# A change to a kernel

A Trainium2 kernel in raw Bass for eight cores. Each change is traced through the code before it is run; then its result is given, and at the end why.

## The inputs

From the reference program:

~~~python
D_MODEL = 2048
BATCH = 1
SEQ = 16384
DEPTH = 1
DEC_BATCH = 16
DEC_SEQ = 64
D_A = D_MODEL // 2
D_B = D_MODEL - D_A
CONV_A_W = 3
CONV_B_W = 31
D_IN = 3 * D_A + 2 * D_B
D_FF = 5632
EPS = 1e-6
def setup_inputs(seed: int = 0) -> dict:
    key = jax.random.key(seed)
    ks = jax.random.split(key, 20)
    f32 = jnp.float32
    nrm = lambda k, shape, scale: jax.random.normal(k, shape, f32) * scale
    gain = lambda k, shape: 1.0 + 0.01 * jax.random.normal(k, shape, f32)
    return {
        "x_prompt": nrm(ks[0], (BATCH, SEQ, D_MODEL), 1.0),
        "x_sample": nrm(ks[1], (DEC_BATCH, DEC_SEQ, D_MODEL), 1.0),
        "state_conv_a": nrm(ks[2], (DEPTH, DEC_BATCH, CONV_A_W - 1, D_A), 1.0),
        "state_conv_b": nrm(ks[3], (DEPTH, DEC_BATCH, CONV_B_W - 1, D_B), 1.0),
        "ffn1_norm": gain(ks[4], (DEPTH, D_MODEL)),
        "ffn1_w_gate": nrm(ks[5], (DEPTH, D_MODEL, D_FF), D_MODEL ** -0.5),
        "ffn1_w_up": nrm(ks[6], (DEPTH, D_MODEL, D_FF), D_MODEL ** -0.5),
        "ffn1_w_down": nrm(ks[7], (DEPTH, D_FF, D_MODEL), D_FF ** -0.5),
        "mix_norm": gain(ks[8], (DEPTH, D_MODEL)),
        "w_in": nrm(ks[9], (DEPTH, D_MODEL, D_IN), D_MODEL ** -0.5),
        "conv_a_w": nrm(ks[10], (DEPTH, CONV_A_W, D_A), CONV_A_W ** -0.5),
        "conv_b_w": nrm(ks[11], (DEPTH, CONV_B_W, D_B), CONV_B_W ** -0.5),
        "conv_b_bias": nrm(ks[12], (DEPTH, D_B), 0.01),
        "conv_b_ln_g": gain(ks[13], (DEPTH, D_B)),
        "conv_b_ln_b": nrm(ks[14], (DEPTH, D_B), 0.01),
        "w_out": nrm(ks[15], (DEPTH, D_A + D_B, D_MODEL), (D_A + D_B) ** -0.5),
        "ffn2_norm": gain(ks[16], (DEPTH, D_MODEL)),
        "ffn2_w_gate": nrm(ks[17], (DEPTH, D_MODEL, D_FF), D_MODEL ** -0.5),
        "ffn2_w_up": nrm(ks[18], (DEPTH, D_MODEL, D_FF), D_MODEL ** -0.5),
        "ffn2_w_down": nrm(ks[19], (DEPTH, D_FF, D_MODEL), D_FF ** -0.5),
        "final_norm": gain(jax.random.fold_in(key, 99), (D_MODEL,)),
    }
~~~

## The kernel

This version passes the check below. Parts that the changes do not touch are left out, as marked.

~~~python
import contextlib
import numpy as np
import concourse.bass as bass
import concourse.mybir as mybir
from concourse.bass_utils import run_bass_kernel_spmd
F32 = mybir.dt.float32
BF16 = mybir.dt.bfloat16
AF = mybir.ActivationFunctionType
ALU = mybir.AluOpType
P = 128
NCORES = 8
NPASS = 3
HALO = 32
SMP = 64
SA = 2
SB = 30
WA = 3
WB = 31
EPS = 1e-6
# ... lines 20 to 26 stand in the diff
        self.step, self.n, self.value, self.handle = step, 0, {}, None
    def up(self, *key):
        self.n += self.step
        assert self.value.setdefault(key, self.n) == self.n, key
        return self.handle, self.step
    def at(self, *key):
        return self.handle, self.value.get(key, 1) if self.handle is None else self.value[key]
    def end(self):
        return self.handle, max(self.value.values(), default=1)
# ... lines 36 to 40 left out
def build_program(D, FF, G, T):
    KC = D // P
    FC = FF // P
    NG = FC // G
    DA = D // 2
    CA = DA // P
    NCW = WA + WB + 3
    HN = T // 2
# ... lines 49 to 51 left out
    xin = dt("xin", [NPASS, P, KC, T], F32, kind="ExternalInput").ap()
    wgu = [dt(f"wgu{f}", [FC, 2, P, KC * P], F32, kind="ExternalInput").ap() for f in (1, 2)]
    wdn = [dt(f"wdn{f}", [NG * KC, P, G * P], F32, kind="ExternalInput").ap() for f in (1, 2)]
# ... lines 55 to 60 left out
    y_d = dt("y", [NPASS, P, KC, T], F32, kind="ExternalOutput").ap()
# ... lines 62 to 64 left out
    ym_d = dt("ym", [NPASS, P, KC, T], BF16, kind="Internal").ap()
    EXB = 3 * SB + T
    EXA = 3 * SA + T
    es = contextlib.ExitStack()
    sb = lambda name, shape, d: es.enter_context(nc.sbuf_tensor(name, shape, d))
    x = sb("x", [P, KC, T], F32)
    h = sb("h", [P, KC, T], BF16)
    ym = sb("ymix", [P, KC, T], BF16)
    actb = sb("actb", [P, G, T], BF16)
    w1 = sb("w1", [P, NW1, KC * P], BF16)
    w2 = sb("w2", [P, NW2, G * P], BF16)
    rows = sb("rows", [P, CA + 3, EXB], F32)
    exa = sb("exa", [P, EXA], F32)
    tmp = sb("tmp", [P, 4, HN], F32)
    sqt = sb("sqt", [P, 2, HN], F32)
    acc = sb("acc", [P, T], F32)
    rstd = sb("rstd", [P, T], F32)
    yst = sb("yst", [P, 2, T], BF16)
    nw = sb("nws", [P, 4, KC], F32)
# ... lines 84 to 86 left out
    sta = sb("sta", [P, CA, SA], F32)
    sinb = sb("sinb", [P, CA, 2, SB], F32)
    sina = sb("sina", [P, CA, 2, SA], F32)
    osta = sb("osta", [P, CA, 3, SA], F32)
    bank = [es.enter_context(nc.psum_tensor(f"bank{i}", [P, 512], F32)) for i in range(NBANK)]
# ... lines 92 to 98 stand in the diff
    nw_in = Sig(16)
    x_first = [Sig(16) for _ in range(KC)]
    x_in = [Sig(16) for _ in range(KC)]
    x_pre = [Sig(16) for _ in range(CA + 4)]
    x_out = [Sig(16) for _ in range(KC)]
    y_first = [Sig(16) for _ in range(KC)]
    ym_in = [Sig(16) for _ in range(4)]
# ... lines 106 to 112 stand in the diff
        for i, s in enumerate(many):
            sigs[f"{name}{i}"] = s
    bank_of = {}
    w1_last, w2_last = {}, {}
    own2 = [HALO if p == 0 else 0 for p in range(NPASS)]
    half1 = [(0, HN), (HN, HN)]
    def half2(p):
        ln = (T - own2[p]) // 2
        return [(own2[p], ln), (own2[p] + ln, ln)]
    norms = []
    for p in range(NPASS):
        norms += [("n1", p), ("n2", p)]
    for p in range(NPASS):
        norms += [("n3", p), ("nf", p)]
    gain = {"n1": 0, "n2": 1, "n3": 2, "nf": 3}
    def cols(nid, n):
        return half1[n] if nid[0] in ("n1", "n2") else half2(nid[1])[n]
# ... lines 130 to 135 left out
    def sq_order(nid):
        if nid == ("n1", 0):
            return [(d, n) for n in range(2) for d in range(KC)]
        if nid[0] == "n1":
            return [(d, n) for d in range(KC) for n in range(2)]
        if nid[0] == "n3":
            return out_order()
        return tail_order(KC, NW2)
    def tail_order(count, tail):
        out = [(d, n) for d in range(count - tail) for n in range(2)]
# ... lines 146 to 157 stand in the diff
        if p < NPASS - 1:
            segs = [(0, T, "zero" if p == 0 else "carry")]
        else:
            segs = [(0, T - 2 * SMP, "carry"), (T - 2 * SMP, SMP, "in0"), (T - SMP, SMP, "in1")]
        out, eo = [], 0
        for s0, ln, kd in segs:
# ... lines 164 to 179 stand in the diff
        return 6 if j >= J_TAP else 0
    def taps_down(q, g):
        return 0 if g > 1 else 2 if q < NPASS - 1 else 1
    def norm_tile(q):
        t = 2 * sum(sum(taps_mixer(q, c, 0)) for c in range(CA))
        for j in range(FC):
# ... lines 186 to 188 left out
            if (j + 1) % G == 0:
                t += KC * taps_down(q, j // G)
    J_LN = [norm_tile(q) for q in range(NPASS)]
    assert max(J_LN) + 9 + CA - 1 < FC and all((j + 6) % G for j in J_LN)
    def prog_pe(e):
        user = [None] * NBANK
        count = {"group": 0, "w1": 0, "w2": 0}
        def take(key, freed_by, freed_at):
            i = count["group"] % NBANK
            count["group"] += 1
            if user[i]:
                e.wait_ge(*user[i][0].at(*user[i][1]))
# ... lines 201 to 211 stand in the diff
                e.wait_ge(*w1_in[i % NW1].at(i))
            return lambda k: w1[:, i % NW1, k * P:(k + 1) * P]
        def w2_tile(i, first):
            if first:
                e.wait_ge(*w2_in[i % NW2].at(i))
            return lambda k: w2[:, i % NW2, k * P:(k + 1) * P]
        def norm_sum(nid, n):
            n0, nl = cols(nid, n)
            ps = take(("ones", nid, n), act, ("sd", nid, n))
            e.wait_ge(*dve.at("acc", nid, KC - 1, n))
            e.matmul(ps[:, 0:nl], lhsT=ones[:], rhs=acc[:, n0:n0 + nl], start=True, stop=True).then_inc(*mm.up("ones", nid, n))
        def ln_sum(q, n):
            n0, nl = half1[n]
            for name, src in (("lsum", lsum), ("lsq", lsq)):
                ps = take((name, q, n), dve, ("lmean", q, n) if name == "lsum" else ("lvar", q, n))
                e.wait_ge(*dve.at(name, q, CA - 1))
                e.matmul(ps[:, 0:nl], lhsT=ones[:], rhs=src[:, n0:n0 + nl], start=True, stop=True).then_inc(*mm.up(name, q, n))
        def ffn(p, f, q, nid_end):
            halves = half1 if f == 0 else half2(p)
# ... lines 231 to 239 stand in the diff
                        lhs = w1_tile(i, n == 0)
# ... lines 241 to 247 stand in the diff
                        if s == 0 and j == 0:
                            if nid == ("n1", 0):
                                norm_sum(nid, n)
                            elif f == 1 and n == 0:
                                norm_sum(nid, 1)
                    if q is not None and n == 1 and j == J_LN[q] + 5:
                        ln_sum(q, 0)
                        ln_sum(q, 1)
                v0 = count["w2"]
                for i, (d, n) in enumerate(down_order(g)):
                    n0, nl = halves[n]
                    ps = take(("down", p, f, g, d, n), dve, ("down", p, f, g, d, n))
                    lhs = w2_tile(v0 + d, n == 0)
# ... lines 261 to 267 stand in the diff
        def mixer(p):
            w0 = count["w1"]
            for c in range(CA):
                for n, (n0, nl) in enumerate(half1):
                    by_g, by_C = ((dve, "gr"), (dve, "cr")) if c == 0 else ((act, "sig"), (act, "cc"))
                    for s, (name, (by, at)) in enumerate((("u", (dve, "glu")), ("g", by_g), ("C", by_C),
                                                          ("v", (dve, "cv")), ("b", (dve, "ya")))):
                        i = w0 + 5 * c + s
                        ps = take((name, p, c, n), by, (at, p, c, n))
                        lhs = w1_tile(i, n == 0)
                        step = None
                        if s == 0 and c == 0:
# ... lines 280 to 290 stand in the diff
        def outp(p):
            w0 = count["w1"]
            for i, (d, n) in enumerate(out_order()):
                n0, nl = half2(p)[n]
                ps = take(("out", p, d, n), dve, ("out", p, d, n))
                lhs = w1_tile(w0 + d, n == 0)
                step = (lambda k: ym_in[k // 4].at(p)) if d == 0 and n == 0 else None
                group(("out", p, d, n), ps, n0, nl, lhs, ym, KC, step)
                w1_last[w0 + d] = ("out", p, d, n)
                if i == 0 and p:
                    norm_sum(("nf", p - 1), 1)
                if i == 2 * (KC - TAIL_O) + TAIL_O + 1:
                    norm_sum(("n3", p), 0)
            count["w1"] += KC
        e.wait_ge(*dve.at("ones"))
        for p in range(NPASS):
            ffn(p, 0, p - 1 if p else None, ("n2", p))
            mixer(p)
        for p in range(NPASS):
            outp(p)
            ffn(p, 1, NPASS - 1 if p == 0 else None, ("nf", p))
        norm_sum(("nf", NPASS - 1), 1)
    def act_square(e, nid, d, n):
        n0, nl = cols(nid, n)
        if nid[0] == "n1":
            e.wait_ge(*(x_in if nid[1] or n else x_first)[d].at("n1", nid[1]))
        elif nid[0] == "n3":
            e.wait_ge(*dve.at("out", nid[1], d, n))
        else:
            e.wait_ge(*dve.at("down", nid[1], 0 if nid[0] == "n2" else 1, NG - 1, d, n))
        if d == 0:
            if norm_before(nid):
                e.wait_ge(*mm.at("ones", norm_before(nid), 1))
# ... lines 324 to 330 left out
    def act_raw(e, nid, d, n):
        n0, nl = cols(nid, n)
        p = nid[1]
        if nid == ("n1", 0):
            e.wait_ge(*nw_in.end())
        elif nid[0] == "n1":
            e.wait_ge(*mm.at("b", p - 1, CA - 1, n))
        elif nid[0] == "n2":
            e.wait_ge(*mm.at("up", p, 0, FC - 1, 1))
        else:
            e.wait_ge(*(mm.at("up", p - 1, 1, FC - 1, 1) if p else mm.at("b", NPASS - 1, CA - 1, 1)))
        e.activation(out=h[:, d, n0:n0 + nl], in_=x[:, d, n0:n0 + nl], func=AF.Identity,
                     scale=nw[:, gain[nid[0]], d:d + 1]).then_inc(*act.up("raw", nid, d, n))
    def act_root(e, nid, n):
        n0, nl = cols(nid, n)
        prev = norm_before(nid)
        if prev:
            e.wait_ge(*dve.at("y" if prev[0] == "nf" else "h", prev, KC - 1, 1))
        e.wait_ge(*mm.at("ones", nid, n))
        e.activation(out=rstd[:, n0:n0 + nl], in_=bank[bank_of[("ones", nid, n)]][:, 0:nl], func=AF.Ln,
                     scale=1.0 / D, bias=EPS).then_inc(*act.up("sd", nid, n))
        e.wait_ge(*act.at("sd", nid, n))
# ... lines 353 to 372 stand in the diff
                    e.wait_ge(*mm.at("gate", p, f, j, n))
                    e.wait_ge(*dve.at("act", p, f, *before[k - 4]))
                    src = bank[bank_of[("gate", p, f, j, n)]][:, 0:nl]
                before.append((j, n))
                e.activation(out=tmp[:, k % 4, 0:nl], in_=src, func=AF.Silu).then_inc(*act.up("silu", p, f, j, n))
                k += 1
                if q is not None:
                    act_ln(e, q, j, n)
            if g == NG - 1:
                for i, (d, n) in enumerate(down_order(g)):
# ... lines 383 to 389 stand in the diff
        if 0 <= c < CA:
            e.wait_ge(*all_taps(q))
            if c >= 3:
# ... lines 393 to 395 left out
        if j == J_LN[q] + 7:
# ... lines 397 to 402 left out
            e.activation(out=lsq[:, n0:n0 + nl], in_=lt0[:, n0:n0 + nl], func=AF.Exp,
                         scale=-0.5).then_inc(*act.up("lrs", q, n))
        c = j - (J_LN[q] + 9)
        if 0 <= c < CA and n == 1:
            e.wait_ge(*dve.at("lcv", q, c))
            e.wait_ge(*(ym_out[c % 2].at(q, c - 2, 1) if c >= 2 else ym_out[c % 2].at(q, CA - 2 + c, 0)))
            e.activation(out=yst[:, c % 2, :], in_=cvo[c], func=AF.Silu, scale=cw[:, c, WA + WB + 1:WA + WB + 2],
                         bias=cw[:, c, WA + WB + 2:WA + WB + 3]).then_inc(*act.up("yb", q, c))
    def act_mixer(e, p):
        act_root(e, ("n2", p), 1)
        for c in range(CA):
            for n, (n0, nl) in enumerate(half1):
                last = c == CA - 1 and n == 1 and p + 1 < NPASS
                if last:
                    for d in range(KC // 2):
                        act_raw(e, ("n1", p + 1), d, 0)
                if c == 0:
                    e.wait_ge(*dve.at("gr", p, c, n))
                    src = tmp[:, n, 0:nl]
                else:
                    e.wait_ge(*mm.at("g", p, c, n))
                    e.wait_ge(*dve.at("glu", p, c - 1, n))
                    src = bank[bank_of[("g", p, c, n)]][:, 0:nl]
                e.activation(out=tmp[:, n, 0:nl], in_=src, func=AF.Sigmoid).then_inc(*act.up("sig", p, c, n))
                if last:
                    for d in range(KC // 2, KC):
                        act_raw(e, ("n1", p + 1), d, 0)
# ... lines 430 to 442 stand in the diff
            for d in range(KC):
                act_raw(e, ("n1", p + 1), d, 1)
    def next_chunks(c, n):
        d = (2 * (c - 5) + n) * KC // 4
        return range(d, d + KC // 4)
    def prog_act(e):
        for d in range(KC):
            act_square(e, ("n1", 0), d, 0)
            act_raw(e, ("n1", 0), d, 0)
        act_root(e, ("n1", 0), 0)
        for p in range(NPASS):
            act_ffn(e, p, 0, p - 1 if p else None, ("n2", p))
            act_mixer(e, p)
        for p in range(NPASS):
            for i, (d, n) in enumerate(out_order()):
                act_square(e, ("n3", p), d, n)
                act_raw(e, ("n3", p), d, n)
                if i == 2 * (KC - TAIL_O) + TAIL_O + 1:
# ... lines 461 to 467 stand in the diff
        if d > 0:
            k = sq_no(nid, d, n)
            if d > 1:
                e.wait_ge(*dve.at("acc", nid, d - 1, n))
            e.tensor_tensor(out=acc[:, n0:n0 + nl], in0=acc[:, n0:n0 + nl], in1=sqt[:, k % 2, 0:nl],
                            op=ALU.add).then_inc(*dve.up("acc", nid, d, n))
            dve.value[("sqadd", k)] = dve.value[("acc", nid, d, n)]
# ... lines 475 to 481 stand in the diff
                                   op0=ALU.mult, op1=ALU.mult).then_inc(*dve.up("h", nid, d, n))
    def dve_times(e, what, out, in0, in1):
        e.tensor_tensor(out=out, in0=in0, in1=in1, op=ALU.mult).then_inc(*dve.up(*what))
        e.wait_ge(*dve.at(*what))
    def dve_down(e, p, f, g, d, n):
        n0, nl = (half1 if f == 0 else half2(p))[n]
        xs = x[:, d, n0:n0 + nl]
        e.wait_ge(*mm.at("down", p, f, g, d, n))
        if g > 0:
            e.wait_ge(*dve.at("down", p, f, g - 1, d, n))
        e.scalar_tensor_tensor(out=xs, in0=bank[bank_of[("down", p, f, g, d, n)]][:, 0:nl], scalar=0.5, in1=xs,
                               op0=ALU.mult, op1=ALU.add).then_inc(*dve.up("down", p, f, g, d, n))
    def taps(e, q, done, count):
        last = q == NPASS - 1
        for t in range(done["taps"], min(done["taps"] + count, TAPS)):
            done["taps"] += 1
            c, k = divmod(t, WB)
            if last:
                ln, e1 = T - 2 * SMP, SB + T - 2 * SMP
                parts = [(rows[:, c, k:k + ln], cvo[c][:, 0:ln]),
                         (rows[:, c, e1:e1 + 2 * (SB + SMP)].rearrange("p (s w) -> p s w", w=SB + SMP)[:, :, k:k + SMP],
                          cvo[c][:, ln:T].rearrange("p (s w) -> p s w", w=SMP))]
            else:
                parts = [(rows[:, c, k:k + T], cvo[c])]
            for i, (src, dst) in enumerate(parts):
                if k == 0:
                    e.wait_ge(*dve.at("past", q, c))
                    e.wait_ge(*dve.at("glu", q, c, 1))
                    if i == 0 and c > 0:
                        e.wait_ge(*dve.at("tap", q, c - 1, WB - 1, len(parts) - 1))
                        if last:
                            e.wait_ge(*ob_out[c - 1].end())
                        else:
                            e.wait_ge(*dve.at("keep", q, c - 1))
                    e.tensor_scalar(out=dst, in0=src, scalar1=cw[:, c, WA:WA + 1], scalar2=cw[:, c, WA + WB:WA + WB + 1],
                                    op0=ALU.mult, op1=ALU.add).then_inc(*dve.up("tap", q, c, k, i))
# ... lines 518 to 523 left out
    def dve_ln(e, q, done, j, n):
        taps(e, q, done, taps_tile(q, j) // 2)
        if j == J_LN[q]:
            if n == 0 and q == NPASS - 1:
                e.wait_ge(*ob_out[CA - 1].end())
# ... lines 529 to 540 left out
        if j == J_LN[q] + 6:
            n0, nl = half1[n]
            e.wait_ge(*mm.at("lsum", q, n))
            e.wait_ge(*mm.at("lsum", q, 1))
            e.tensor_scalar(out=lsum[:, n0:n0 + nl], in0=bank[bank_of[("lsum", q, n)]][:, 0:nl], scalar1=1.0 / DA,
                            scalar2=None, op0=ALU.mult).then_inc(*dve.up("lmean", q, n))
            e.wait_ge(*dve.at("lmean", q, n))
            e.tensor_tensor(out=lt0[:, n0:n0 + nl], in0=lsum[:, n0:n0 + nl], in1=lsum[:, n0:n0 + nl],
                            op=ALU.mult).then_inc(*dve.up("lmsq", q, n))
            e.wait_ge(*dve.at("lmsq", q, n))
            e.wait_ge(*mm.at("lsq", q, n))
            e.scalar_tensor_tensor(out=lt1[:, n0:n0 + nl], in0=bank[bank_of[("lsq", q, n)]][:, 0:nl], scalar=1.0 / DA,
                                   in1=lt0[:, n0:n0 + nl], op0=ALU.mult, op1=ALU.subtract).then_inc(*dve.up("lvar", q, n))
        c = j - (J_LN[q] + 9)
        if 0 <= c < CA and n == 0:
            e.wait_ge(*act.at("lrs", q, 1))
            e.tensor_tensor(out=cvo[c], in0=cvo[c], in1=lsum, op=ALU.subtract).then_inc(*dve.up("lc", q, c))
            e.wait_ge(*dve.at("lc", q, c))
            e.tensor_tensor(out=cvo[c], in0=cvo[c], in1=lsq, op=ALU.mult).then_inc(*dve.up("lcv", q, c))
    def dve_ffn(e, p, f, q, done, nid_end):
        halves = half1 if f == 0 else half2(p)
# ... lines 562 to 578 stand in the diff
                    if k >= 4:
                        e.wait_ge(*dve.at("act", p, f, *before[k - 4]))
                    elif f == 0 and p > 0 or f == 1 and p == 0:
                        e.wait_ge(*dve.at("ya", p - 1 if f == 0 else NPASS - 1, CA - 1, 1))
                    elif f == 1:
                        e.wait_ge(*dve.at("act", p - 1, 1, FC - 1, 1))
# ... lines 585 to 591 stand in the diff
                                in1=bank[bank_of[("up", p, f, j, n)]][:, 0:nl], op=ALU.mult).then_inc(*dve.up("act", p, f, j, n))
                before.append((j, n))
                k += 1
                if q is not None:
                    dve_ln(e, q, done, j, n)
            for i, (d, n) in enumerate(down_order(g)):
                dve_down(e, p, f, g, d, n)
                if g < NG - 1:
                    if q is not None and (taps_down(q, g) == 2 or n == 1):
                        taps(e, q, done, min(taps_down(q, g), 1))
                    continue
# ... lines 603 to 616 stand in the diff
    def dve_mixer(e, p, done):
        segb, sega = segments(p, SB), segments(p, SA)
        done["taps"] = 0
        for c in range(CA):
# ... lines 621 to 623 left out
            for i, (s0, ln, kd, eo) in enumerate(segb):
# ... lines 625 to 632 left out
            for i, (s0, ln, kd, eo) in enumerate(sega):
                dst = exa[:, eo:eo + SA]
                if kd == "zero":
                    t = e.memset(dst, 0.0)
                else:
                    t = e.tensor_copy(out=dst, in_=sta[:, c, :] if kd == "carry" else sina[:, c, int(kd[-1]), :])
# ... lines 639 to 645 stand in the diff
                    e.wait_ge(*act.at("rstd", ("n2", p), n))
                    e.wait_ge(*dve.at("act", p, 0, FC - 1, 1))
                    e.wait_ge(*mm.at("g", p, c, n))
                    e.tensor_tensor(out=t0, in0=bank[bank_of[("g", p, c, n)]][:, 0:nl], in1=r,
                                    op=ALU.mult).then_inc(*dve.up("gr", p, c, n))
                e.wait_ge(*act.at("sig", p, c, n))
                if c == 0:
                    dve_times(e, ("sr", p, n), t0, t0, r)
                pcs = pieces(n, segb)
                for i, (bo, ln, tc, sg) in enumerate(pcs):
                    ec = sg[3] + SB + (tc - sg[0])
                    t = e.tensor_tensor(out=rows[:, c, ec:ec + ln], in0=bank[bank_of[("u", p, c, n)]][:, bo:bo + ln],
                                        in1=tmp[:, n, bo:bo + ln], op=ALU.mult)
                t.then_inc(*dve.up("glu", p, c, n))
# ... lines 660 to 671 stand in the diff
                                        in1=tmp[:, 2 + n, bo:bo + ln], op=ALU.mult)
# ... lines 673 to 678 stand in the diff
                        o = tmp[:, 2 + n, bo:bo + ln]
                        if k == 0:
                            t = e.tensor_scalar(out=o, in0=exa[:, ec:ec + ln], scalar1=cw[:, c, 0:1], scalar2=None,
                                                op0=ALU.mult)
                        else:
                            t = e.scalar_tensor_tensor(out=o, in0=exa[:, ec:ec + ln], scalar=cw[:, c, k:k + 1], in1=o,
                                                       op0=ALU.mult, op1=ALU.add)
# ... lines 686 to 700 stand in the diff
                        for m in range(2):
                            dve_add(e, ("n1", p + 1), d, m)
            e.wait_ge(*dve.at("glu", p, c, 1))
            if p < NPASS - 1:
                e.tensor_copy(out=stb[:, c, :], in_=rows[:, c, T:T + SB])
                e.tensor_copy(out=sta[:, c, :], in_=exa[:, T:T + SA]).then_inc(*dve.up("keep", p, c))
            else:
                for i, (s0, ln, kd, eo) in enumerate(sega):
                    t = e.tensor_copy(out=osta[:, c, i, :], in_=exa[:, eo + ln:eo + ln + SA])
                t.then_inc(*dve.up("keep", p, c))
    def prog_dve(e):
        done = {"taps": 0}
        e.memset(ones[:], 1.0).then_inc(*dve.up("ones"))
        for d in range(KC):
            dve_add(e, ("n1", 0), d, 0)
        e.wait_ge(*nw_in.end())
        for p in range(NPASS):
            dve_ffn(e, p, 0, p - 1 if p else None, done, ("n2", p))
            if p == 0:
                e.wait_ge(*cst.end())
            dve_mixer(e, p, done)
        for p in range(NPASS):
            order = out_order()
            for i, (d, n) in enumerate(order):
                n0, nl = half2(p)[n]
                e.wait_ge(*mm.at("out", p, d, n))
                before = x[:, d, n0:n0 + nl]
                if p == 0 or d >= len(pre):
                    e.wait_ge(*x_in[d].at("x1", p))
                else:
                    before = pre[d][:, n0:n0 + nl]
                    e.wait_ge(*x_pre[d].at(p))
                    e.wait_ge(*y_first[d].at(p - 1))
                    if n == 1:
                        e.wait_ge(*x_out[d].at("y", p - 1))
                e.tensor_tensor(out=x[:, d, n0:n0 + nl], in0=bank[bank_of[("out", p, d, n)]][:, 0:nl],
                                in1=before, op=ALU.add).then_inc(*dve.up("out", p, d, n))
                if i >= 1:
                    dve_add(e, ("n3", p), *order[i - 1])
            dve_add(e, ("n3", p), *order[-1])
            dve_ffn(e, p, 1, NPASS - 1 if p == 0 else None, done, ("nf", p))
            dve_out(e, ("nf", p), 0, KC, 1)
    def prog_pool(e):
        count = {"w1": 0, "w2": 0}
        def load1(src):
            i = count["w1"]
            count["w1"] += 1
            if i >= NW1:
                e.wait_ge(*mm.at(*w1_last[i - NW1]))
            e.dma_start(out=w1[:, i % NW1, :], in_=src).then_inc(*w1_in[i % NW1].up(i))
        def load2(src):
            i = count["w2"]
            count["w2"] += 1
            if i >= NW2:
                e.wait_ge(*mm.at(*w2_last[i - NW2]))
            e.dma_start(out=w2[:, i % NW2, :], in_=src).then_inc(*w2_in[i % NW2].up(i))
        def ffn(f, loaded=0):
            for g in range(NG):
                for i in range(max(2 * g * G, loaded), 2 * (g + 1) * G):
                    load1(wgu[f][i // 2, i % 2])
                for d in range(KC):
                    load2(wdn[f][g * KC + d])
        for i in range(2):
# ... lines 764 to 777 stand in the diff
            e.dma_start(out=x[:, d, 0:HN], in_=xin[0, :, d, 0:HN]).then_inc(*x_first[d].up("n1", 0))
        for d in range(KC):
            e.dma_start(out=x[:, d, HN:T], in_=xin[0, :, d, HN:T]).then_inc(*x_in[d].up("n1", 0))
        e.dma_start(out=cw[:].rearrange("p c k -> p (c k)"), in_=cw_d).then_inc(*cst.up(1))
        e.dma_start(out=sinb[:].rearrange("p c s k -> p (c s k)"), in_=sb_d).then_inc(*cst.up(2))
        e.dma_start(out=sina[:].rearrange("p c s k -> p (c s k)"), in_=sa_d).then_inc(*cst.up(3))
        for p in range(NPASS):
            if p:
                store_yb(e, p - 1)
            for d in range(KC):
                e.wait_ge(*dve.at("down", p, 0, NG - 1, d, 1))
                e.dma_start(out=x1_d[p, :, d, :], in_=x[:, d, :]).then_inc(*x_out[d].up("x1", p))
            for c in range(CA):
                if 1 <= c <= 4:
                    for d in range(4 * c - 4, 4 * c):
                        e.wait_ge(*dve.at("h", ("n2", p), d, 1))
                        e.wait_ge(*x_out[d].at("x1", p))
                        if p + 1 < NPASS:
                            e.dma_start(out=x[:, d, :], in_=xin[p + 1, :, d, :]).then_inc(*x_in[d].up("n1", p + 1))
                        else:
                            e.dma_start(out=x[:, d, :], in_=x1_d[0, :, d, :]).then_inc(*x_in[d].up("x1", 0))
                if p == NPASS - 1 and c == 4:
                    load_ym(e, 0)
                if p == NPASS - 1:
                    e.wait_ge(*dve.at("glu", p, c, 1))
                    for i, (s0, ln, kd, eo) in enumerate(segments(p, SB)):
# ... lines 804 to 810 stand in the diff
        for p in range(NPASS):
            if p == 0:
                store_yb(e, NPASS - 1)
            if p + 1 < NPASS:
                load_ym(e, p + 1)
            if p + 1 < NPASS:
                for d in range(len(pre)):
                    if p == 0:
                        e.wait_ge(*act.at("yb", NPASS - 1, CA - 1))
                        e.wait_ge(*dve.at("lcv", NPASS - 1, CA - 1))
                    else:
                        e.wait_ge(*dve.at("out", p, d, 1))
# ... lines 823 to 829 stand in the diff
                for d in range(len(pre), KC):
                    e.wait_ge(*y_first[d].at(p))
                    e.wait_ge(*x_out[d].at("y", p))
                    e.dma_start(out=x[:, d, :], in_=x1_d[p + 1, :, d, :]).then_inc(*x_in[d].up("x1", p + 1))
        for d in range(KC):
            e.wait_ge(*x_out[d].end())
            e.wait_ge(*y_first[d].end())
        for s in range(CA):
            e.wait_ge(*ob_out[s].end())
        e.wait_ge(*oa_out.end())
# ... lines 840 to 853 stand in the diff
        s.n, s.handle = 0, es.enter_context(nc.semaphore(name))
    with es:
        with nc.Block() as block:
            @block.tensor
            def _(e):
                prog_pe(e)
            @block.scalar
            def _(e):
                prog_act(e)
            @block.vector
            def _(e):
                prog_dve(e)
            @block.gpsimd
            def _(e):
                prog_pool(e)
            @block.sync
            def _(e):
                prog_sp(e)
    return nc
def prep_inputs(inp, G):
    f = lambda a: np.ascontiguousarray(np.asarray(a, dtype=np.float32))
    xp = f(inp["x_prompt"])[0]
    xs = f(inp["x_sample"])
    SEQ, D = xp.shape
    KC = D // P
    DA = D // 2
    CA = DA // P
    FC = inp["ffn1_w_gate"].shape[-1] // P
    NG = FC // G
    PT = SEQ // NCORES
    T = (HALO + PT + 2 * SMP) // NPASS
# ... lines 885 to 925 left out
    CA = DA // P
# ... lines 927 to 943 left out
def kernel(**inputs):
    D = inputs["x_prompt"].shape[-1]
    FF = inputs["ffn1_w_gate"].shape[-1]
    G = pick_group(FF // P)
# ... lines 948 to 951 left out
~~~

## The check

Each version is built for the chip and then run in the instruction-level simulator with its race detector on. The run must end, and the outputs must be finite and agree with the reference within bounds. A version can fail by a data race, a semaphore race, a deadlock, NaN or inf, wrong values, a read of memory that it has not written, or a refusal by the build. The simulator fills memory that was never written with NaN and refuses most reads of bytes that still belong to an earlier tile.

## Change 1, to the kernel above

~~~diff
--- before.py
+++ after.py
@@ -20,7 +20,6 @@
 NW1 = 6
 NW2 = 5
 NBANK = 8
-LEAD = 3
 TAIL_O = 4
 class Sig:
     def __init__(self, step=1):
@@ -92,7 +91,7 @@
     cvo = [rows[:, (c - 1) % (CA + 1), 0:T] for c in range(CA)]
     pre = [rows[:, d, 0:T] for d in range(CA + 3)] + [exa[:, 0:T]]
     lsum, lsq, lt0, lt1 = rows[:, CA - 1, 0:T], rows[:, CA + 1, 0:T], rows[:, CA + 2, 0:T], exa[:, 0:T]
-    mm, act, dve = Sig(), Sig(), Sig()
+    mm, act, dve, pool = Sig(), Sig(), Sig(), Sig()
     w1_in = [Sig(16) for _ in range(NW1)]
     w2_in = [Sig(16) for _ in range(NW2)]
     cst = Sig(16)
@@ -106,7 +105,7 @@
     ym_out = [Sig(16) for _ in range(2)]
     ob_out = [Sig(16) for _ in range(CA)]
     oa_out = Sig(16)
-    sigs = {"mm": mm, "act": act, "dve": dve, "cst": cst, "nw_in": nw_in, "oa_out": oa_out}
+    sigs = {"mm": mm, "act": act, "dve": dve, "pool": pool, "cst": cst, "nw_in": nw_in, "oa_out": oa_out}
     for name, many in (("w1_in", w1_in), ("w2_in", w2_in), ("x_first", x_first), ("x_in", x_in),
                        ("x_pre", x_pre), ("x_out", x_out), ("y_first", y_first), ("ym_in", ym_in),
                        ("ym_out", ym_out), ("ob_out", ob_out)):
@@ -146,12 +145,17 @@
         return out + [(d, n) for n in range(2) for d in range(count - tail, count)]
     def lead_order(j0, count):
         return [(j, n) for n in range(2) for j in range(j0, j0 + count)]
-    def ffn_order(g):
+    def lead(nid):
+        return 2 if nid == ("n1", 0) else 3
+    def ffn_order(nid, g):
         if g == 0:
-            return lead_order(0, LEAD) + lead_order(LEAD, 2) + [(j, n) for j in range(LEAD + 2, G) for n in range(2)]
+            m = lead(nid)
+            return lead_order(0, m) + lead_order(m, 2) + [(j, n) for j in range(m + 2, G) for n in range(2)]
         return [(j, n) for j in range(g * G, (g + 1) * G) for n in range(2)]
     def out_order():
         return lead_order(0, NW1) + tail_order(KC, TAIL_O)[2 * NW1:]
+    def others(p, d):
+        return p == NPASS - 1 and d % 3 == 2
     def down_order(g):
         return tail_order(KC, NW2 if g == NG - 1 else 0)
     def segments(p, S):
@@ -164,16 +168,18 @@
             out.append((s0, ln, kd, eo))
             eo += S + ln
         return out
-    def pieces(n, segs):
+    def skip(p, n):
+        return HALO - SA if p == 0 and n == 0 else 0
+    def pieces(n, segs, off=0):
         n0, nl = half1[n]
         res = []
         for sg in segs:
-            a, b = max(n0, sg[0]), min(n0 + nl, sg[0] + sg[1])
+            a, b = max(n0 + off, sg[0]), min(n0 + nl, sg[0] + sg[1])
             if a < b:
                 res.append((a - n0, b - a, a, sg))
         return res
     TAPS = CA * WB
-    J_TAP = LEAD + 1
+    J_TAP = 4
     def taps_mixer(q, c, n):
         return {0: (0, 0), 1: (0, 0), 5: (2, 3), 6: (2, 3)}.get(c, (4, 4))
     def taps_tile(q, j):
@@ -201,11 +207,11 @@
             user[i] = (freed_by, freed_at)
             bank_of[key] = i
             return bank[i]
-        def group(key, ps, n0, nl, lhs, rhs, nk, stepwise=None):
+        def group(key, ps, n0, nl, lhs, rhs, nk, stepwise=None, off=0):
             for k in range(nk):
                 if stepwise is not None:
                     e.wait_ge(*stepwise(k))
-                t = e.matmul(ps[:, 0:nl], lhsT=lhs(k), rhs=rhs[:, k, n0:n0 + nl], start=(k == 0), stop=(k == nk - 1))
+                t = e.matmul(ps[:, off:nl], lhsT=lhs(k), rhs=rhs[:, k, n0 + off:n0 + nl], start=(k == 0), stop=(k == nk - 1))
             t.then_inc(*mm.up(*key))
         def w1_tile(i, first):
             if first:
@@ -231,9 +237,9 @@
             nid = ("n1", p) if f == 0 else ("n3", p)
             w0 = count["w1"]
             for g in range(NG):
-                for j, n in ffn_order(g):
+                for j, n in ffn_order(nid, g):
                     n0, nl = halves[n]
-                    raw = j < LEAD
+                    raw = j < lead(nid)
                     for s, name, freed in ((0, "gate", (dve, "gr") if raw else (act, "silu")), (1, "up", (dve, "act"))):
                         i = w0 + 2 * j + s
                         ps = take((name, p, f, j, n), freed[0], (freed[1], p, f, j, n))
@@ -241,7 +247,7 @@
                         step = None
                         if s == 0 and j == 0:
                             step = lambda k: act.at("raw", nid, k, n)
-                        elif s == 0 and j == LEAD:
+                        elif s == 0 and j == lead(nid):
                             step = lambda k: dve.at("h", nid, k, n)
                         group((name, p, f, j, n), ps, n0, nl, lhs, h, KC, step)
                         w1_last[i] = (name, p, f, j, n)
@@ -261,7 +267,7 @@
                     step = (lambda k: dve.at("act", p, f, g * G + k, n)) if d == 0 else None
                     group(("down", p, f, g, d, n), ps, n0, nl, lhs, actb, G, step)
                     w2_last[v0 + d] = ("down", p, f, g, d, n)
-                    if g == NG - 1 and i == 2 * (KC - NW2) + NW2 + 1:
+                    if g == NG - 1 and i == 2 * (KC - NW2) + NW2 + (nid_end[0] == "n2"):
                         norm_sum(nid_end, 0)
                 count["w2"] += KC
             count["w1"] += 2 * FC
@@ -280,11 +286,11 @@
                             step = lambda k: act.at("raw", ("n2", p), k, n)
                         elif s == 0 and c == 1:
                             step = lambda k: dve.at("h", ("n2", p), k, n)
-                        group((name, p, c, n), ps, n0, nl, lhs, h, KC, step)
+                        group((name, p, c, n), ps, n0, nl, lhs, h, KC, step, skip(p, n) if s > 1 else 0)
                         w1_last[i] = (name, p, c, n)
                         if c == 0 and s == 0 and n == 0:
                             norm_sum(("n2", p), 1)
-                        if c == CA - 1 and s == 2 and n == 0 and p + 1 < NPASS:
+                        if c == CA - 1 and s == 4 and n == 0 and p + 1 < NPASS:
                             norm_sum(("n1", p + 1), 0)
                             norm_sum(("n1", p + 1), 1)
             count["w1"] += NWIN
@@ -353,20 +359,21 @@
         e.activation(out=rstd[:, n0:n0 + nl], in_=rstd[:, n0:n0 + nl], func=AF.Exp,
                      scale=-0.5).then_inc(*act.up("rstd", nid, n))
     def head_chunks(j):
-        return range((0, 4, 10)[j], (4, 10, KC)[j])
+        return range((0, 6)[j], (6, KC)[j])
     def act_ffn(e, p, f, q, nid_end):
         halves = half1 if f == 0 else half2(p)
+        nid = ("n1", p) if f == 0 else ("n3", p)
         k, before = 0, []
         for g in range(NG):
-            for j, n in ffn_order(g):
+            for j, n in ffn_order(nid, g):
                 n0, nl = halves[n]
-                if p == 0 and f == 0 and j < LEAD and n == 0:
+                if p == 0 and f == 0 and j < lead(nid) and n == 0:
                     for d in head_chunks(j):
                         act_square(e, ("n1", 0), d, 1)
                         act_raw(e, ("n1", 0), d, 1)
                 elif p == 0 and f == 0 and j == 0 and n == 1:
                     act_root(e, ("n1", 0), 1)
-                if j < LEAD:
+                if j < lead(nid):
                     e.wait_ge(*dve.at("gr", p, f, j, n))
                     src = tmp[:, k % 4, 0:nl]
                 else:
@@ -383,7 +390,7 @@
                     act_square(e, nid_end, d, n)
                     if nid_end[0] == "n2":
                         act_raw(e, nid_end, d, n)
-                    if i == 2 * (KC - NW2) + NW2 + 1:
+                    if i == 2 * (KC - NW2) + NW2 + (nid_end[0] == "n2"):
                         act_root(e, nid_end, 0)
     def act_ln(e, q, j, n):
         c = 2 * (j - J_LN[q]) + n
@@ -430,13 +437,14 @@
                 if c > 0:
                     e.wait_ge(*mm.at("C", p, c, n))
                     e.wait_ge(*dve.at("ya", p, c - 1, n))
-                    e.activation(out=tmp[:, 2 + n, 0:nl], in_=bank[bank_of[("C", p, c, n)]][:, 0:nl],
+                    o = skip(p, n)
+                    e.activation(out=tmp[:, 2 + n, o:nl], in_=bank[bank_of[("C", p, c, n)]][:, o:nl],
                                  func=AF.Identity).then_inc(*act.up("cc", p, c, n))
                 if p + 1 < NPASS and c in (5, 6):
                     for d in next_chunks(c, n):
                         for m in range(2):
                             act_square(e, ("n1", p + 1), d, m)
-                if p + 1 < NPASS and c == CA - 1 and n == 0:
+                if last:
                     act_root(e, ("n1", p + 1), 0)
                     act_root(e, ("n1", p + 1), 1)
         if p + 1 < NPASS:
@@ -461,7 +469,22 @@
                     act_root(e, ("n3", p), 0)
             act_root(e, ("n3", p), 1)
             act_ffn(e, p, 1, NPASS - 1 if p == 0 else None, ("nf", p))
+            if p == NPASS - 1:
+                act_last(e, 0)
             act_root(e, ("nf", p), 1)
+        act_last(e, 1)
+        n0, nl = half2(NPASS - 1)[1]
+        for d in range(1, KC, 2):
+            e.wait_ge(*(act if others(NPASS - 1, d) else dve).at("y", ("nf", NPASS - 1), d, 1))
+            e.dma_start(out=y_d[NPASS - 1, :, d, n0:n0 + nl], in_=x[:, d, n0:n0 + nl]).then_inc(
+                *x_out[d].up("y", NPASS - 1))
+    def act_last(e, n):
+        n0, nl = half2(NPASS - 1)[n]
+        for d in range(KC):
+            if others(NPASS - 1, d):
+                e.wait_ge(*pool.at("yr", d, n))
+                e.activation(out=x[:, d, n0:n0 + nl], in_=x[:, d, n0:n0 + nl], func=AF.Identity,
+                             scale=nw[:, 3, d:d + 1]).then_inc(*act.up("y", ("nf", NPASS - 1), d, n))
     def dve_add(e, nid, d, n):
         n0, nl = cols(nid, n)
         e.wait_ge(*act.at("sq", nid, d, n))
@@ -475,7 +498,7 @@
     def dve_h(e, nid, n):
         n0, nl = cols(nid, n)
         e.wait_ge(*act.at("rstd", nid, n))
-        e.wait_ge(*(mm.at("b", nid[1], 0, n) if nid[0] == "n2" else mm.at("up", nid[1], 0 if nid[0] == "n1" else 1, LEAD - 1, n)))
+        e.wait_ge(*(mm.at("b", nid[1], 0, n) if nid[0] == "n2" else mm.at("up", nid[1], 0 if nid[0] == "n1" else 1, lead(nid) - 1, n)))
         for d in range(KC):
             g = nw[:, gain[nid[0]], d:d + 1]
             e.scalar_tensor_tensor(out=h[:, d, n0:n0 + nl], in0=x[:, d, n0:n0 + nl], scalar=g, in1=rstd[:, n0:n0 + nl],
@@ -562,17 +585,17 @@
         nid = ("n1", p) if f == 0 else ("n3", p)
         k, before = 0, []
         for g in range(NG):
-            for j, n in ffn_order(g):
+            for j, n in ffn_order(nid, g):
                 n0, nl = halves[n]
                 t = tmp[:, k % 4, 0:nl]
-                if p == 0 and f == 0 and j < LEAD and n == 0:
+                if p == 0 and f == 0 and j < lead(nid) and n == 0:
                     for d in head_chunks(j):
                         dve_add(e, nid, d, 1)
                 if j == 0 and n == 1:
                     dve_h(e, nid, 0)
-                elif j == LEAD and n == 0:
+                elif j == lead(nid) and n == 0:
                     dve_h(e, nid, 1)
-                if j < LEAD:
+                if j < lead(nid):
                     r = rstd[:, n0:n0 + nl]
                     e.wait_ge(*act.at("rstd", nid, n))
                     e.wait_ge(*mm.at("gate", p, f, j, n))
@@ -585,7 +608,7 @@
                     e.tensor_tensor(out=t, in0=bank[bank_of[("gate", p, f, j, n)]][:, 0:nl], in1=r,
                                     op=ALU.mult).then_inc(*dve.up("gr", p, f, j, n))
                 e.wait_ge(*act.at("silu", p, f, j, n))
-                if j < LEAD:
+                if j < lead(nid):
                     dve_times(e, ("sr", p, f, j, n), t, t, r)
                 e.wait_ge(*mm.at("up", p, f, j, n))
                 e.tensor_tensor(out=actb[:, j - g * G, n0:n0 + nl], in0=t,
@@ -603,14 +626,18 @@
                 if i >= 1:
                     dve_add(e, nid_end, *down_order(g)[i - 1])
                 r = i - (2 * (KC - NW2) + NW2)
-                if nid_end[0] == "nf" and r >= 2:
-                    dve_out(e, nid_end, 5 * (r - 2), 5 * (r - 1) if r < NW2 - 1 else KC, 0)
+                if nid_end[0] == "nf" and r in (2, 3):
+                    dve_out(e, nid_end, 2 * r - 4, 2 * r - 2, 0)
             if g == NG - 1:
                 dve_add(e, nid_end, *down_order(g)[-1])
+                if nid_end[0] == "nf":
+                    dve_out(e, nid_end, 4, KC, 0)
     def dve_out(e, nid, d0, d1, n):
         n0, nl = cols(nid, n)
         e.wait_ge(*act.at("rstd", nid, n))
         for d in range(d0, d1):
+            if others(nid[1], d):
+                continue
             e.wait_ge(*act.at("sq", nid, d, n))
             e.scalar_tensor_tensor(out=x[:, d, n0:n0 + nl], in0=x[:, d, n0:n0 + nl], scalar=nw[:, 3, d:d + 1],
                                    in1=rstd[:, n0:n0 + nl], op0=ALU.mult, op1=ALU.mult).then_inc(*dve.up("y", nid, d, n))
@@ -639,7 +666,9 @@
             t.then_inc(*dve.up("pasta", p, c))
             for n in range(2):
                 n0, nl = half1[n]
-                t0, t1, r = tmp[:, n, 0:nl], tmp[:, 2 + n, 0:nl], rstd[:, n0:n0 + nl]
+                off = skip(p, n)
+                t0, r = tmp[:, n, 0:nl], rstd[:, n0:n0 + nl]
+                t1, r1 = tmp[:, 2 + n, off:nl], rstd[:, n0 + off:n0 + nl]
                 if (c, n) in ((0, 1), (1, 0)):
                     dve_h(e, ("n2", p), c)
                 if c == 0:
@@ -660,12 +689,12 @@
                 taps(e, p, done, taps_mixer(p, c, n)[0])
                 if c == 0:
                     e.wait_ge(*mm.at("C", p, c, n))
-                    dve_times(e, ("cr", p, c, n), t1, bank[bank_of[("C", p, c, n)]][:, 0:nl], r)
-                    dve_times(e, ("cr2", p, n), t1, t1, r)
+                    dve_times(e, ("cr", p, c, n), t1, bank[bank_of[("C", p, c, n)]][:, off:nl], r1)
+                    dve_times(e, ("cr2", p, n), t1, t1, r1)
                 else:
                     e.wait_ge(*act.at("cc", p, c, n))
                 e.wait_ge(*mm.at("v", p, c, n))
-                pcs = pieces(n, sega)
+                pcs = pieces(n, sega, off)
                 for i, (bo, ln, tc, sg) in enumerate(pcs):
                     ec = sg[3] + SA + (tc - sg[0])
                     t = e.tensor_tensor(out=exa[:, ec:ec + ln], in0=bank[bank_of[("v", p, c, n)]][:, bo:bo + ln],
@@ -673,6 +702,9 @@
                 t.then_inc(*dve.up("cv", p, c, n))
                 e.wait_ge(*dve.at("pasta", p, c))
                 e.wait_ge(*dve.at("cv", p, c, n))
+                off += SA if off else 0
+                t1, r1 = tmp[:, 2 + n, off:nl], rstd[:, n0 + off:n0 + nl]
+                pcs = pieces(n, sega, off)
                 for k in range(WA):
                     for i, (bo, ln, tc, sg) in enumerate(pcs):
                         ec = sg[3] + k + (tc - sg[0])
@@ -686,15 +718,15 @@
                     t.then_inc(*dve.up("tapa", p, c, n, k))
                     e.wait_ge(*dve.at("tapa", p, c, n, k))
                 if c == 0:
-                    dve_times(e, ("tr", p, n), t1, t1, r)
+                    dve_times(e, ("tr", p, n), t1, t1, r1)
                 e.wait_ge(*mm.at("b", p, c, n))
                 if n == 0:
                     if c >= 2:
                         e.wait_ge(*ym_out[c % 2].at(p, c - 2, 0))
                     elif p > 0:
                         e.wait_ge(*ym_out[c % 2].at(p - 1, CA - 2 + c, 1))
-                e.tensor_tensor(out=yst[:, c % 2, n0:n0 + nl], in0=tmp[:, 2 + n, 0:nl],
-                                in1=bank[bank_of[("b", p, c, n)]][:, 0:nl], op=ALU.mult).then_inc(*dve.up("ya", p, c, n))
+                e.tensor_tensor(out=yst[:, c % 2, n0 + off:n0 + nl], in0=t1, in1=bank[bank_of[("b", p, c, n)]][:, off:nl],
+                                op=ALU.mult).then_inc(*dve.up("ya", p, c, n))
                 taps(e, p, done, taps_mixer(p, c, n)[1])
                 if p + 1 < NPASS and c in (5, 6):
                     for d in next_chunks(c, n):
@@ -764,14 +796,24 @@
             load1(wgu[0][0, i])
         for d in range(KC - 4, KC):
             e.wait_ge(*x_first[d].end())
+        for i in range(2, 4):
+            load1(wgu[0][i // 2, i % 2])
+        for d in range(KC - 4, KC):
+            e.wait_ge(*x_in[d].at("n1", 0))
         for p in range(NPASS):
-            ffn(0, 2 if p == 0 else 0)
+            ffn(0, 4 if p == 0 else 0)
             for i in range(NWIN):
                 load1(win[i])
         for p in range(NPASS):
             for d in range(KC):
                 load1(wout[d])
             ffn(1)
+        for n, (n0, nl) in enumerate(half2(NPASS - 1)):
+            e.wait_ge(*act.at("rstd", ("nf", NPASS - 1), n))
+            for d in range(KC):
+                if others(NPASS - 1, d):
+                    xs = x[:, d, n0:n0 + nl]
+                    e.tensor_tensor(out=xs, in0=xs, in1=rstd[:, n0:n0 + nl], op=ALU.mult).then_inc(*pool.up("yr", d, n))
     def prog_sp(e):
         e.dma_start(out=nw[:].rearrange("p a k -> p (a k)"), in_=nw_d).then_inc(*nw_in.up(0))
         for d in range(KC):
@@ -804,7 +846,8 @@
                         a = eo + ln
                         e.dma_start(out=ob_d[c, i], in_=rows[:, c, a:a + SB]).then_inc(*ob_out[c].up(i))
                 e.wait_ge(*dve.at("ya", p, c, 1))
-                e.dma_start(out=ym_d[p, :, c, :], in_=yst[:, c % 2, :]).then_inc(*ym_out[c % 2].up(p, c, 0))
+                a = own2[p]
+                e.dma_start(out=ym_d[p, :, c, a:T], in_=yst[:, c % 2, a:T]).then_inc(*ym_out[c % 2].up(p, c, 0))
             if p == NPASS - 1:
                 e.wait_ge(*dve.at("keep", p, CA - 1))
                 e.dma_start(out=oa_d, in_=osta[:].rearrange("p c s k -> p (c s k)")).then_inc(*oa_out.up(0))
@@ -823,7 +866,9 @@
                     e.dma_start(out=pre[d], in_=x1_d[p + 1, :, d, :]).then_inc(*x_pre[d].up(p + 1))
             for n, (n0, nl) in enumerate(half2(p)):
                 for d in range(KC):
-                    e.wait_ge(*dve.at("y", ("nf", p), d, n))
+                    if p == NPASS - 1 and n == 1 and d % 2:
+                        continue
+                    e.wait_ge(*(act if others(p, d) else dve).at("y", ("nf", p), d, n))
                     e.dma_start(out=y_d[p, :, d, n0:n0 + nl], in_=x[:, d, n0:n0 + nl]).then_inc(
                         *(x_out[d].up("y", p) if n else y_first[d].up(p)))
             if p + 1 < NPASS:
@@ -840,14 +885,16 @@
     def store_yb(e, q):
         for c in range(CA):
             e.wait_ge(*act.at("yb", q, c))
-            e.dma_start(out=ym_d[q, :, CA + c, :], in_=yst[:, c % 2, :]).then_inc(*ym_out[c % 2].up(q, c, 1))
+            a = own2[q]
+            e.dma_start(out=ym_d[q, :, CA + c, a:T], in_=yst[:, c % 2, a:T]).then_inc(*ym_out[c % 2].up(q, c, 1))
     def load_ym(e, p):
         for s in range(2):
             e.wait_ge(*ym_out[s].at(p, CA - 2 + s, 1))
         if p:
             e.wait_ge(*mm.at("out", p - 1, KC - 1, 1))
+        a = own2[p]
         for i in range(4):
-            e.dma_start(out=ym[:, 4 * i:4 * i + 4, :], in_=ym_d[p, :, 4 * i:4 * i + 4, :]).then_inc(*ym_in[i].up(p))
+            e.dma_start(out=ym[:, 4 * i:4 * i + 4, a:T], in_=ym_d[p, :, 4 * i:4 * i + 4, a:T]).then_inc(*ym_in[i].up(p))
     for prog in (prog_pe, prog_act, prog_dve, prog_pool, prog_sp):
         prog(Blank())
     for name, s in sigs.items():
~~~

### Trace

1. The diff, hunk by hunk.
 - `LEAD` becomes `lead(nid)`, 2 for ("n1",0) and 3 otherwise. `ffn_order`, `head_chunks`, `dve_h` and the raw branches follow it, and `J_TAP` is the constant 4.
 - A new signal `pool` is added to `sigs`.
 - `others(p, d)` marks chunks 2, 5, 8, 11, 14 of the last pass. Their final scaling moves to GpSimd (times `rstd`) and ScalarE (times gain).
 - `skip(p, n)` gives 30 for pass 0, half 0. The C, v and b matmuls, `cc`, `cr`, the conv pieces and `ya` start at that offset, and `ym_d` transfers start at `own2`.
 - `norm_sum` positions move, for nf and for n1 of the next pass, and `act_root` moves with them.
 - `dve_out` is re-split and skips `others`.
 - The Pool queue loads w1 tiles 2 and 3 early and waits on `x_in`.
 - `prog_act` gets `act_last` and DMA stores of y for odd d, half 1, last pass, incrementing `x_out[d]`. `prog_sp` skips those stores.

2. Sizes: T = (32 + 2048 + 128)/3 = 736, HN = 368, KC = 16, CA = 8, FC = 44.

3. Lead of 2: does the raw work for half 1 of pass 0 still cover all chunks? `head_chunks(0)` is 0..5 and `head_chunks(1)` is 6..15, run at (0,0) and (1,0). The order is (0,0), (1,0), (0,1), (1,1), (2,0)... `act_root(("n1",0),1)` runs at (0,1), after all 16 squares. On VectorE `dve_add` runs in the same two places, and `dve_h(nid,0)` at (0,1) waits on `up` of j = 1, half 0, which TensorE issues before it. `dve_h(nid,1)` falls at (2,0) and waits on `up` (1,1). The h step is attached at j = 2. The three queues agree.

4. Pass 0 skip: is anything below the offset read? C, v and b write bank columns 30..367. `cr` reads `[:, off:nl]` with `r1` from the same offset; `cc` reads from o = 30. `pieces(0, sega, 30)` gives bo = 30, tc = 30, ec = 0 + 2 + 30 = 32, so exa columns 32 up are written. After `off += SA`, off = 32; the taps read exa from ec = 0 + k + 32, the first column being 32, which is written. `ya` writes yst from 32, and the stores start at a = own2[0] = 32; the load of ym for pass 0 also starts at 32, and `half2(0)` begins at 32. Columns below 32 are never consumed. That suspicion closes.

5. Moved norm for n1: `norm_sum` now follows b(7,0), for p+1 < NPASS. The bank sequence is ones0, ones1, then u, g, C, v, b of half 1, then gate and up of the next pass. Up (0,0) is 8 takes after ones0 and waits on "sd" half 0. ScalarE issues `act_root` after cc(7,1), which needs C(7,1), earlier on TensorE. No cycle is there.

6. GpSimd finishing work: x and `rstd` are SBUF operands, legal for that engine. The wait is on "rstd" for nf, n. ScalarE's Exp follows "sd", which waited on mm "ones", which waited on acc for KC - 1, which follows every square of that half and hence every `down` result. `act_last` waits on `pool.at("yr", d, n)`. Ordered.

7. The odd-d stores: how are values of `x_out[d]` numbered when two engines increment it? The code is
 `self.n += self.step` and `self.value.setdefault(key, self.n)`.
 So a key's value depends on the order in which the Python code calls `up`. The numbering run is `for prog in (prog_pe, prog_act, prog_dve, prog_pool, prog_sp): prog(Blank())`, ScalarE before SP. Until this change every printed `up` on `x_out` stands in `prog_sp`. Now `prog_act` ends with
 `for d in range(1, KC, 2)` ... `.then_inc(*x_out[d].up("y", NPASS - 1))`.
 For d = 1 the first call is therefore ("y", 2) = 16. Then `prog_sp` runs: ("x1",0) = 32, ("x1",1) = 48, ("x1",2) = 64, ("y",0) = 80, ("y",1) = 96. For d = 0 the numbers remain ("x1",0) = 16 and so on.

8. Does the second tracing run correct this? `s.n, s.handle = 0, ...` resets only n; `value` persists, and the assert in `up` demands the same numbers. The block order is tensor, scalar, vector, gpsimd, sync, again ScalarE before SP, so the assert holds and the numbering stays. The build does not object on that account.

9. Execution for d = 1, pass 0. SP waits on `down` of the last group, then issues the x1 store with an increment of 16 on `x_out[1]`. The Trainium skill's DMA page says that a DMA's completion adds 16 in all, so the semaphore reads 16. At c = 1, d runs over 0..3:
 `e.wait_ge(*x_out[d].at("x1", p))`.
 For d = 0 it asks for 16 and passes. For d = 1 it asks for 32.

10. Can anything else lift `x_out[1]` to 32? The other increments are SP's own ("x1",1) and later ones, all behind this wait in SP's program, and ScalarE's single store at the very end of `prog_act`. ScalarE reaches that only after `act_square(("n1",1), 1, m)` has waited on `x_in[1].at("n1", 1)`, whose DMA is the very one SP issues after the blocked wait. Nor can pass 0's `ya` store be issued for c = 1, so pass 0's later chunks stall as well: `ym_out[1].at(0, 1, 0)`, needed at c = 3, never arrives. The cycle is SP on ScalarE's last store, ScalarE on SP's load.

11. Earlier failures in pass 0? The stall comes in the mixer of pass 0. Before that lie only the FFN1 start of step 3 and the skip of step 4. The Pool queue's early `load1` of tiles 2 and 3 uses slots below NW1 = 6 with no reuse, and its wait on `x_in` 12..15 is met by SP loads that wait on nothing printed from Pool. `ffn(0, 4)` resumes at index 4 without a repeat. Nothing fails there.

12. Weighing: the blocked wait on `x_out[1]` is certain on every schedule, since the number required is twice what can be in the semaphore. The remaining new accesses closed. The forecast is a hang in pass 0, with SP at c = 1, d = 1 waiting for 32 while the semaphore stands at 16.

Verdict before the run: it deadlocks (chance of passing: 3 in 100).

### Result

The version deadlocked.

~~~text
DeadlockException: Deadlock detected!
simulate(): machine quiescent with 5 timeline(s) still parked — deadlock:
  Core 0: DVE waits for SP, SP waits for ACT, ACT waits for PE, PE waits for DVE.
  Core 0: DVE is stuck at I-40198 (EventSemaphore, just before kernel.py:728): ym_out1 (Sem199) is 0 and must be >= 16. SP I-50620 (DMACopy, kernel.py:850) would add 16, but comes 9 instructions after I-50611, where SP is stuck; 23 more instructions would add to it.
  Core 0: SP is stuck at I-50611 (EventSemaphore, just before kernel.py:838): x_out1 (Sem163) is 16 and must be >= 32. ACT I-39103 (DMACopy, kernel.py:479) would add 16, but comes 3205 instructions after I-35898, where ACT is stuck; 4 more instructions would add to it.
  Core 0: ACT is stuck at I-35898 (EventSemaphore, just before kernel.py:441): mm (Sem100) is 350 and must be >= 351. PE I-5700 (Matmult, kernel.py:214) would add 1, but comes 17 instructions after I-5683, where PE is stuck; 1845 more instructions would add to it.
  Core 0: PE is stuck at I-5683 (EventSemaphore, just before kernel.py:214): dve (Sem102) is 431 and must be >= 432. DVE I-40199 (TensorTensor, kernel.py:728) would add 1, but comes 1 instruction after I-40198, where DVE is stuck; 3253 more instructions would add to it.
  Core 0: PL is stuck at I-48719 (EventSemaphore, just before kernel.py:782): mm (Sem100) is 350 and must be >= 354. PE I-5700 (Matmult, kernel.py:214) would add 1, but comes 17 instructions after I-5683, where PE is stuck; 1845 more instructions would add to it.
~~~

## Trying a fix

Steps 7 to 10 already found it: ScalarE is numbered first, so its last store takes 16 on x_out1 and SP's x1 store becomes 32, the count SP awaits at kernel.py:838 while 16 stands. That store needs its own signal, awaited before SP ends.

~~~diff
--- before.py
+++ after.py
@@ -106,8 +106,9 @@
     ob_out = [Sig(16) for _ in range(CA)]
     oa_out = Sig(16)
+    y_last = [Sig(16) for _ in range(KC // 2)]
     sigs = {"mm": mm, "act": act, "dve": dve, "pool": pool, "cst": cst, "nw_in": nw_in, "oa_out": oa_out}
     for name, many in (("w1_in", w1_in), ("w2_in", w2_in), ("x_first", x_first), ("x_in", x_in),
                        ("x_pre", x_pre), ("x_out", x_out), ("y_first", y_first), ("ym_in", ym_in),
-                       ("ym_out", ym_out), ("ob_out", ob_out)):
+                       ("ym_out", ym_out), ("ob_out", ob_out), ("y_last", y_last)):
         for i, s in enumerate(many):
             sigs[f"{name}{i}"] = s
@@ -478,5 +479,5 @@
             e.wait_ge(*(act if others(NPASS - 1, d) else dve).at("y", ("nf", NPASS - 1), d, 1))
             e.dma_start(out=y_d[NPASS - 1, :, d, n0:n0 + nl], in_=x[:, d, n0:n0 + nl]).then_inc(
-                *x_out[d].up("y", NPASS - 1))
+                *y_last[d // 2].up(NPASS - 1))
     def act_last(e, n):
         n0, nl = half2(NPASS - 1)[n]
@@ -880,4 +881,6 @@
             e.wait_ge(*x_out[d].end())
             e.wait_ge(*y_first[d].end())
+            if d % 2:
+                e.wait_ge(*y_last[d // 2].end())
         for s in range(CA):
             e.wait_ge(*ob_out[s].end())
~~~

On odd d, x_out again counts only SP's stores: x1 of pass 0 is 16, y of pass 1 is 80, and both tracing runs agree. Eight more semaphores, each raised once, bring the named total to 116. The code after the stall has not run yet; GpSimd's scaling, the moved norms and the offsets close on reading. The main risk lies in left-out lines. Chance of passing: 88 in 100.

The patched version passed the check.

The run confirms that with `y_last` the kernel completes with no deadlock, no race reported and outputs within bounds; the patched version was not run on a chip. The patch cures the fault and gives up nothing of the change: ScalarE still issues the odd-d stores. The added end waits replace the cover that `x_out[d].end()` was meant to give those stores. No run tested them alone, so their need is not proven.

## Why change 1 failed

`Sig.up` hands out totals in the order in which the builder calls it, while a semaphore rises in the order in which the increments execute. The two agree only if a signal's calls are traced in that order. The rule comes from the kernel's code. Before the change it held for `x_out`, because the printed increments all stood in `prog_sp`, in program order, and each store's count was waited for before the next store on the same `x_out[d]` was issued.

The emitted wait could not be satisfied on a chip either. The Trainium skill's page on debugging hangs lists unsatisfiable semaphore waits as a usual cause, so a chip would hang (not run).

The trace in hindsight. The forecast of a hang was right, and steps 7 and 9 decided it. Step 10's `ym_out[1].at(0, 1, 0)` stall is where DVE stopped. Step 10's last sentence misnames the cycle: ScalarE never reached its wait on SP's load, which comes at c = 5. It stopped at c = 4 on `mm` for C, behind PE, which waits for DVE's `ya` of c = 3, which waits for SP's `ym_d` store of c = 1. Step 1 also puts `ya` at offset 30, where the code starts it at 32, as step 4 says. The failing run stopped inside pass 0's mixer, so it left steps 5 and 6 and the load of `ym` in step 4 untested; the patched version contains that code unchanged and passed the check.

To carry over. When a change adds, moves or reorders increments of a counting signal whose totals the builder hands out, number the keys in the order the builder traces the programs and compare that with the order in which the increments execute.
